# A change to a kernel

A Trainium2 kernel in raw Bass. Each change is traced through the code before it is run; then its result is given, and at the end why.

## The inputs

From the reference program:

~~~python
D_MODEL = 1024
BATCH = 1
SEQ = 256
DEPTH = 2
CHUNK = 64
PLE_DIM = 256
NORM_EPS = 1e-6
A_HEADS = 8
A_KV_HEADS = 2
A_GROUP = A_HEADS // A_KV_HEADS
A_HEAD_DIM = 64
A_WINDOW = 128
A_WINDOW_CHUNKS = A_WINDOW // CHUNK
ROPE_THETA = 10000.0
B_HEADS = 4
B_HEAD_DIM = 128
B_WIDTH = B_HEADS * B_HEAD_DIM
B_CONV = 4
C_WIDTH = 512
C_BLOCKS = 8
C_BLOCK_DIM = C_WIDTH // C_BLOCKS
C_CONV = 4
LRU_C = 8.0
PEER_HEADS = 8
PEER_NKEYS = 128
PEER_EXPERTS = PEER_NKEYS * PEER_NKEYS
PEER_QDIM = 256
PEER_HALF = PEER_QDIM // 2
PEER_TOPK = 16
PEER_TOKEN_BLOCK = 128
A_Q_DIM = A_HEADS * A_HEAD_DIM
A_KV_DIM = A_KV_HEADS * A_HEAD_DIM
IN_SIZES = (A_Q_DIM, A_KV_DIM, A_KV_DIM, 3 * B_WIDTH, B_HEADS, B_HEADS, B_WIDTH, C_WIDTH, C_WIDTH, D_MODEL, D_MODEL, D_MODEL)
IN_COLS = sum(IN_SIZES)
kernel_name = 'hybrid_swa_deltanet_rglru_peer_trunk'
~~~

The reference program's inputs, by name, type and shape:

~~~text
x: float32 [1, 256, 1024]
p: float32 [2, 1, 256, 256]
positions: int32 [1, 256]
norm_mix: float32 [2, 1024]
w_in: float32 [2, 1024, 6920]
attn_sinks: float32 [2, 8]
dn_conv: float32 [2, 4, 1536]
dn_a_log: float32 [2, 4]
dn_dt_bias: float32 [2, 4]
dn_norm: float32 [2, 128]
lru_conv_w: float32 [2, 4, 512]
lru_conv_b: float32 [2, 512]
lru_w_a: float32 [2, 8, 64, 64]
lru_b_a: float32 [2, 512]
lru_w_i: float32 [2, 8, 64, 64]
lru_b_i: float32 [2, 512]
lru_lambda: float32 [2, 512]
w_branch_a: float32 [2, 512, 1024]
w_branch_b: float32 [2, 512, 1024]
w_branch_c: float32 [2, 512, 1024]
w_out: float32 [2, 1024, 1024]
norm_ffn: float32 [2, 1024]
peer_w_q: float32 [2, 1024, 2048]
peer_sub_keys: float32 [2, 8, 2, 128, 128]
peer_u: float32 [2, 16384, 1024]
peer_v: float32 [2, 16384, 1024]
norm_ple: float32 [2, 1024]
ple_w_gate: float32 [2, 1024, 1024]
ple_w_proj: float32 [2, 256, 1024]
norm_final: float32 [1024]
~~~

## The kernel

This version passes the check below. Parts that the changes do not touch are left out, as marked.

~~~python
from contextlib import ExitStack
import numpy as np
import concourse.bass as bass
from concourse import mybir
D_MODEL, SEQ, DEPTH, CHUNK = 1024, 256, 2, 64
A_HEADS, A_KV, A_DH = 8, 2, 64
B_HEADS, B_DH, C_WIDTH = 4, 128, 512
PLE_DIM = 256
HEADS, NKEYS, TOPK = 8, 128, 16
EPS = 1e-6
ROPE_THETA = 10000.0
LRU_C = 8.0
P = 128
KT = D_MODEL // P
MT_ = SEQ // P
RING = 4
HIGHS = 2
STREAM = ([f"bqkv{i}" for i in range(6)] + ["aq0", "aq1", "akv", "cx0", "cx1", "bg0", "bg1"]
# ... lines 19 to 24 left out
NPAIR = len(STREAM)
assert NPAIR % RING == 0
AT = {name: n for n, name in enumerate(STREAM)}
# ... lines 28 to 30 left out
def split_units(pair, unit=0):
    return 2 * (pair - sum(w < pair for w in WHOLE)) + unit + 1
MOVING, _at = {}, 0
for _name, _n in [("norm1", 4), ("ya", 2), ("ob", 2), ("yc", 2), ("mix", 4), ("norm2", 4), ("coef", 64), ("norm3", 4)]:
    MOVING[_name] = _at
# ... lines 36 to 47 stand in the diff
                  ("ba", 4), ("bi", 4), ("lam", 4), ("dnorm", 1), ("sink", A_HEADS), ("alog", B_HEADS),
                  ("dt", B_HEADS), ("wba", KT * 8)]:
# ... lines 50 to 56 stand in the diff
    AX = mybir.AxisListType.X
    ADD, SUB, MUL, MAX = ALU.add, ALU.subtract, ALU.mult, ALU.max
    ctx = ExitStack()
    with ctx:
        start_of = {}
        def sb(name, shape, dt=f32):
            start_of[name] = (nc.sbuf_base + 31) // 32 * 32
            return ctx.enter_context(nc.sbuf_tensor(name, shape, dt))
        def over_(name, shape, dt, under, words=0):
            return nc.alloc_sbuf_tensor_at(name, shape, dt, offset=start_of[under] + 4 * words)
        ring = [sb(f"ring{i}", [P, 2048]) for i in range(RING)]
        low = [over_(f"low{i}", [P, 2048], f32r, f"ring{i}") for i in range(RING)]
        high = [sb(f"high{i}", [P, 2048], f32r) for i in range(HIGHS)]
        h = sb("h", [P, KT, SEQ])
        n = sb("n", [P, KT, SEQ])
        n_low = over_("n_low", [P, KT, SEQ], f32r, "n")
# ... lines 73 to 92 stand in the diff
        def area(at, *shape):
            size = int(np.prod(shape))
            v = big[:, at:at + size]
            if len(shape) == 2:
                v = v.rearrange("p (a b) -> p a b", a=shape[0])
            elif len(shape) == 3:
                v = v.rearrange("p (a b c) -> p a b c", a=shape[0], b=shape[1])
            return v
        def two(b):
            return bank[b][:, :].rearrange("p (u t) -> p u t", u=2)
        def four(b):
            return bank[b][:, :].rearrange("p (u t) -> p u t", u=4)
        ident, ones, tri = c("ident"), c("ones"), c("tri")
# ... lines 106 to 169 left out
        beta = tiny[:, 136:144].rearrange("p (m a) -> p m a", m=2)
        ag = tiny[:, 144:152].rearrange("p (m a) -> p m a", m=2)
        gs = tiny[:, 152:184].rearrange("p (m k a) -> p m k a", m=2, k=4)
        egs = tiny[:, 184:216].rearrange("p (m k a) -> p m k a", m=2, k=4)
# ... lines 174 to 199 stand in the diff
        trig = sem("trig")
        stored = sem("stored")
        stored_out = sem("stored_out")
        class Order:
            def __init__(self, engine, chain):
                self.engine, self.chain, self.n = engine, chain, 0
            def link(self, ins):
                self.n += 1
                ins.then_inc(self.chain, 1)
                self.engine.wait_ge(self.chain, self.n)
# ... lines 210 to 224 stand in the diff
                o.link(nc.vector.tensor_scalar(turns, turns, -12582912.0, None, ADD))
                step1 = 6.28125
                step2 = round((2 * np.pi - step1) * 2 ** 20) / 2 ** 20
                step3 = float(2 * np.pi - step1 - step2)
# ... lines 229 to 238 left out
                nc.vector.tensor_scalar(sin[:, :], sin[:, :], c("sign"), None, MUL).then_inc(setup2, 1)
# ... lines 240 to 249 left out
        with nc.Fori(0, DEPTH) as layer:
            with nc.Block() as block:
                @block.sync
                def _(sync):
# ... lines 254 to 259 stand in the diff
                    with sync.Fori(1, NPAIR // RING) as lap:
                        for i in range(RING):
                            sync.wait_ge(S["used"], (lap - 1) * (2 * RING) + 2 * (i + 1))
                            load(i, layer * NPAIR + lap * RING + i)
                @block.tensor
                def _(pe):
                    mmul = nc.tensor.matmul
                    def arrived(pair, lap=None):
                        i, k = pair % RING, 16 * (pair // RING + 1)
                        pe.wait_ge(slot[i], k if lap is None else lap * 16 + k)
                        return ring[i]
                    def parts(pair, unit, lap=None):
                        k = split_units(pair, unit)
                        pe.wait_ge(S["low_ready"], k if lap is None else lap * (2 * RING) + k)
                        return high[pair % HIGHS], low[pair % RING]
                    def moving(name, step=None):
                        pe.wait_ge(S["x_low"], MOVING[name] + step + 1)
                    def product(dst, w, at, x_high, x_low, first, final, loose=False):
                        w_high, w_low = w[0][:, at:at + P], w[1][:, at:at + P]
                        mmul(dst, w_high, x_high, start=first, stop=False, skip_group_check=loose)
                        mmul(dst, w_high, x_low, start=False, stop=False, skip_group_check=loose)
                        return mmul(dst, w_low, x_high, start=False, stop=final, skip_group_check=loose)
                    def norm_sums(k, b=6):
                        for t in range(KT):
                            if t % 2 == 0:
# ... lines 285 to 293 stand in the diff
                            for t in range(KT):
                                if fresh and not u and t % 2 == 0:
                                    moving(fresh, t // 2)
                                last = product(two(base + use % 2)[:, u, :], w, (u * KT + t) * P,
                                               n_high[:, t, :], n_low[:, t, :], t == 0, t == KT - 1)
                            last.then_inc(S["used"], 1)
                    use = iter(range(27))
# ... lines 301 to 315 left out
                    last.then_inc(S["ba_full"], 1)
                    for name in ("aq0", "aq1", "akv", "cx0"):
                        fill(name)
                    pe.wait_ge(S["pj_free"], 9)
                    for u in range(5):
                        last = mmul(two(4 + u // 2)[:, u % 2, :], c("rot"), z[:, 12 + u, :], start=True, stop=True)
                    last.then_inc(S["rot_full"], 1)
                    for m in range(MT_):
                        last = nc.tensor.transpose(bank[7][:, m * P:(m + 1) * P], z[:, 17, m * P:(m + 1) * P], ident)
                    last.then_inc(S["rot_full"], 1)
                    for name in ("cx1", "bg0", "bg1", "cy0"):
                        fill(name)
                    pe.wait_ge(S["roped"], 1)
                    pe.wait_ge(S["vtok_ready"], 1)
                    for m in range(MT_):
                        for hd in range(A_HEADS):
                            half_ = slice(64 * (hd // 4), 64 * (hd // 4) + 64)
# ... lines 333 to 336 left out
                        last.then_inc(S["scores_full"], 1)
                    fill("cy1")
                    pe.wait_ge(S["l2sq_ready"], 1)
                    pe.wait_ge(S["masked"], 6)
                    for b in range(4):
                        last = mmul(bank[2 + b][:, :], ones, l2[:, 2 * b:2 * b + 2, :], start=True, stop=True)
                    last.then_inc(S["l2_full"], 1)
                    fill("ga0")
                    pe.wait_ge(S["normed"], 1)
                    for hd in range(A_HEADS):
                        last = nc.tensor.transpose(four(6 + hd // 4)[:, hd % 4, :], sc0[:, hd, :], ident)
                    last.then_inc(S["pt_full"], 1)
                    pe.wait_ge(S["normed"], 2)
                    pe.wait_ge(S["l2_root"], 4)
# ... lines 351 to 365 left out
                    for m in range(MT_):
                        chunk = c("chunk")
# ... lines 368 to 435 left out
                    for ch in range(SEQ // CHUNK):
# ... lines 437 to 455 left out
                        last.then_inc(S["o_full"], 1)
                        if ch < 3:
                            for hd, at in heads(m):
                                last = mmul(bank[7][:, at], lo[rows, m, at], vn[rows, at], start=True, stop=True)
                            last.then_inc(S["s_full"], 1)
                        if ch == 0:
                            fill("gc3")
                    pe.wait_ge(S["xc_ready"], 1)
                    pe.wait_ge(S["o_ready"], 4)
# ... lines 465 to 468 left out
                    last.then_inc(S["used"], 2)
                    pe.wait_ge(S["osq_ready"], 1)
                    for k, b in enumerate((7, 2)):
                        last = mmul(bank[b][:, :], ones, osq[:, 2 * k:2 * k + 2, :], start=True, stop=True)
                    last.then_inc(S["osum_full"], 1)
                    y_parts = {"ya": (n_high[:, 0:4, :], n_low[:, 0:4, :]), "ob": (n_high[:, 4:8, :], n_low[:, 4:8, :]),
                               "yc": (yc_high, yc_low)}
                    for q, (name, y) in enumerate((("wa0", "ya"), ("wa1", "ya"), ("wb0", "ob"), ("wb1", "ob"),
                                                   ("wc0", "yc"), ("wc1", "yc"))):
                        moving(y, 1)
                        if q < 2:
                            pe.wait_ge(S["lru_gates"], 8)
                        else:
                            pe.wait_ge(S["br_read"], q - 1)
                        for u in range(2):
# ... lines 484 to 488 left out
                            last.then_inc(S["used"], 1)
                    pe.wait_ge(S["br_read"], 6)
                    for i, b in enumerate((7, 2, 3, 4)):
                        for u in range(2):
# ... lines 493 to 498 left out
                            last.then_inc(S["used"], 1)
# ... lines 500 to 503 left out
                    pe.wait_ge(S["pj_free"], 35)
                    for m in range(MT_):
                        for hs in range(16):
                            b = 2 + (4 * m + hs // 4) % 6
                            if m and hs == 8:
                                pe.wait_ge(S["sub_ready"], 2)
                            last = mmul(four(b)[:, hs % 4, :], qt[:, hs, m * P:(m + 1) * P],
                                        w[:, hs * P:(hs + 1) * P], start=True, stop=True)
# ... lines 512 to 518 stand in the diff
                    pe.wait_ge(S["sub_ready"], 8)
                    for m in range(MT_):
# ... lines 521 to 546 stand in the diff
                                last = product(two(2 + t // 2)[:, t % 2, :], w, (e * KT + t) * P,
                                               n_high[:, at, :], n_low[:, at, :],
# ... lines 549 to 560 stand in the diff
                            norm_sums(3, 2)
                        for k in range(2):
                            at = (t * 2 + k) * P
                            last = mmul(two(PLE_BANKS[t // 2])[:, t % 2, :], w[:, at:at + P], ple[:, k, :],
                                        start=k == 0, stop=k == 1)
                    last.then_inc(S["used"], 2)
# ... lines 567 to 569 left out
                def _(act):
                    A = nc.scalar.activation
                    o = Order(act, S["achain"])
                    def used(units, lap=None):
                        act.wait_ge(S["used"], units if lap is None else lap * (2 * RING) + units)
                    def split(pair, unit, lap=None):
                        if pair in WHOLE or pair >= NPAIR:
                            return
                        if not unit:
                            i, k = pair % RING, 16 * (pair // RING + 1)
                            act.wait_ge(slot[i], k if lap is None else lap * 16 + k)
                        if pair >= HIGHS:
                            used(2 * (pair - HIGHS) + unit + 1, lap)
                        cols = slice(unit * 1024, (unit + 1) * 1024)
                        A(high[pair % HIGHS][:, cols], ring[pair % RING][:, cols], ACT.Copy).then_inc(S["high_ready"], 1)
                    def empty(name, use, out_, func, lap=None, base=0):
                        pair = AT[name]
                        split(pair + HIGHS, 0, lap)
                        used(2 * (pair + 1), lap)
                        A(out_, two(base + use % 2), func).then_inc(S["pj_free"], 1)
                        split(pair + HIGHS, 1, lap)
                    def split_moving(dst, src):
                        A(dst, src, ACT.Copy).then_inc(S["x_high"], 1)
                    def split_n(k, i):
                        act.wait_ge(S["n_ready"], 4 * (k - 1) + i + 1)
                        split_moving(n_high[:, 2 * i:2 * i + 2, :], n[:, 2 * i:2 * i + 2, :])
                    use = iter(range(27))
# ... lines 597 to 600 left out
                    def square(k, i):
                        if k > 1:
                            act.wait_ge(S["h_new"], 4 * (k - 2) + i + 1)
                        A(sq[:, 2 * i:2 * i + 2, :], h[:, 2 * i:2 * i + 2, :], ACT.Square).then_inc(S["squares"], 1)
                    def root(k, b=6):
                        act.wait_ge(S["sums"], k)
                        A(rms, bank[b][:, 0:SEQ], ACT.Sqrt, scale=1.0 / D_MODEL, bias=eps[:, :]).then_inc(S["rms_ready"], 1)
# ... lines 608 to 618 left out
                    for i in range(6):
                        act.wait_ge(S["conv_ready"], i + 1)
# ... lines 621 to 686 left out
                    for k in range(4):
                        A(lt[:, k, :], lr[:, k, :], ACT.Tanh, scale=lrs[:, k:k + 1]).then_inc(S["tanh_ready"], 1)
                    act.wait_ge(S["osum_full"], 1)
                    for k, b in enumerate((7, 2)):
                        A(ors[:, 2 * k:2 * k + 2, :], two(b), ACT.Sqrt, scale=1.0 / B_DH, bias=eps[:, :])\
                            .then_inc(S["o_root"], 1)
                    act.wait_ge(S["tanh_ready"], 4)
                    A(lroot[:, :, :], lt[:, :, :], ACT.Sqrt).then_inc(S["lru_sqrt"], 1)
# ... lines 695 to 697 left out
                    act.wait_ge(S["yb_ready"], 1)
# ... lines 699 to 703 left out
                    act.wait_ge(S["yc_ready"], 1)
# ... lines 705 to 710 left out
                    for half_ in range(2):
                        split(wo0 + half_, 0)
                        split(wo0 + half_, 1)
                        act.wait_ge(S["br_read"], 5 + half_)
# ... lines 715 to 729 left out
                    act.wait_ge(S["sub_full"], 1)
                    for k in range(8):
                        if k == 4:
                            used(2 * (AT["keys"] + 1))
                        A(sub[:, k // 4, (k % 4) * 512:(k % 4 + 1) * 512], bank[2 + k % 6][:, :], ACT.Copy)\
                            .then_inc(S["sub_ready"], 1)
# ... lines 736 to 738 left out
                    def gelus(laps, done):
                        with act.Fori(0, laps) as lap:
                            for i in range(done, done + RING):
                                empty(f"u{i}", 35 + i, act_h[:, bass.ds(lap * (2 * RING) + 2 * i, 2), :],
                                      ACT.Gelu_apprx_tanh, lap)
                    gelus(6, 0)
                    act.wait_ge(S["exp_in"], 1)
                    A(picks[:, :, 2, :], picks[:, :, 2, :], ACT.Exp).then_inc(S["exp_out"], 1)
# ... lines 747 to 789 stand in the diff
                        square(3, i)
                    root(3, 2)
                    for i in range(4):
                        split_n(3, i)
                    split(AT["pg1"], 0)
# ... lines 795 to 798 left out
                def _(pool):
                    TT = nc.gpsimd.tensor_tensor
                    def lower(pair, lap=None):
                        for unit in range(2):
                            k = split_units(pair, unit)
                            pool.wait_ge(S["high_ready"], k if lap is None else lap * (2 * RING) + k)
                            cols = slice(unit * 1024, (unit + 1) * 1024)
                            TT(low[pair % RING][:, cols], ring[pair % RING][:, cols],
                               high[pair % HIGHS][:, cols].bitcast(f32), SUB).then_inc(S["low_ready"], 1)
                    def lower_all(first, end):
                        laps = (end - first) // RING
                        with pool.Fori(0, laps) as lap:
                            for i in range(RING):
                                lower(first + i, lap)
                        for pair in range(first + laps * RING, end):
# ... lines 814 to 827 stand in the diff
                    V = nc.vector
                    o = Order(dve, S["vchain"])
                    TS, TT, STT = V.tensor_scalar, V.tensor_tensor, V.scalar_tensor_tensor
                    def over(ap, count):
                        return ap.unsqueeze(1).to_broadcast([P, count, ap.shape[1]])
                    def along(ap, count):
                        return ap.unsqueeze(2).to_broadcast([P, ap.shape[1], count])
                    def used(name):
                        dve.wait_ge(S["used"], 2 * (AT[name] + 1))
                    def lower(name, step, dst, src, high_):
                        dve.wait_ge(S["x_high"], MOVING[name] + step + 1)
                        TT(dst, src, high_.bitcast(f32), SUB).then_inc(S["x_low"], 1)
# ... lines 840 to 842 left out
                    def normalise(k, weight):
                        dve.wait_ge(S["rms_ready"], k)
                        o.link(V.reciprocal(rstd, rms))
                        for i in range(4):
                            for t in (2 * i, 2 * i + 1):
                                last = STT(n[:, t, :], h[:, t, :], s(weight)[:, t:t + 1], rstd, MUL, MUL)
                            last.then_inc(S["n_ready"], 1)
                        for i in range(4):
                            lower_n(f"norm{k}", i)
                    def conv(dst, src, w, bias=None):
                        units = range(len(src))
                        for u in units:
                            last = TS(dst[u], src[u], w[u][3], None, MUL) if bias is None else \
                                TS(dst[u], src[u], w[u][3], bias[u], MUL, ADD)
                        for tap in (2, 1, 0):
                            o.link(last)
                            back = 3 - tap
# ... lines 860 to 866 stand in the diff
                        us = (2 * i, 2 * i + 1)
                        w = s("bconv")
                        conv([cv[:, u, :] for u in us], [z[:, u, :] for u in us],
                             [[w[:, 4 * u + k:4 * u + k + 1] for k in range(4)] for u in us]).then_inc(S["conv_ready"], 1)
                    dve.wait_ge(S["ba_full"], 1)
# ... lines 872 to 875 left out
                    STT(sa, sp, -1.0, sp, MUL, MAX).then_inc(S["sp_in"], 1)
                    dve.wait_ge(S["sp_exp"], 3)
# ... lines 878 to 892 left out
                    last.then_inc(S["alpha_ready"], 1)
                    dve.wait_ge(S["rot_full"], 1)
# ... lines 895 to 898 left out
                    TT(qk[:, :, :], qk[:, :, :], ropet[:, :, :], ADD).then_inc(S["roped"], 1)
                    scale = float(A_DH) ** -0.5
                    dve.wait_ge(S["scores_full"], 1)
                    for b in range(2):
                        STT(sc0[:, 4 * b:4 * b + 4, :], four(2 + b), scale, over(c("mask0"), 4), MUL, ADD)\
                            .then_inc(S["masked"], 1)
                    dve.wait_ge(S["scores_full"], 2)
                    for b in range(4):
                        STT(sc1[:, 2 * b:2 * b + 2, :], two(4 + b), scale, over(c("mask1"), 2), MUL, ADD)\
                            .then_inc(S["masked"], 1)
                    dve.wait_ge(S["masked"], 6)
# ... lines 910 to 913 left out
                    TT(esink, over(s("sink"), 2), mx, SUB).then_inc(S["rowmax_ready"], 1)
                    dve.wait_ge(S["exps_ready"], 17)
                    o.link(TT(den, den, esink, ADD))
                    o.link(V.reciprocal(den, den))
                    TT(sc0[:, :, :], sc0[:, :, :], along(den[:, 0, :], P), MUL).then_inc(S["normed"], 1)
                    TT(sc1[:, :, :], sc1[:, :, :], along(den[:, 1, :], SEQ), MUL).then_inc(S["normed"], 1)
                    dve.wait_ge(S["l2_root"], 4)
                    o.link(V.reciprocal(l2[:, :, :], l2[:, :, :]))
                    dve.wait_ge(S["silu_ready"], 4)
                    STT(cv[:, 0:4, :], cv[:, 0:4, :], float(B_DH) ** -0.5, l2[:, 0:4, :], MUL, MUL)
                    TT(cv[:, 4:8, :], cv[:, 4:8, :], l2[:, 4:8, :], MUL).then_inc(S["qkn_ready"], 1)
                    dve.wait_ge(S["pv_full"], 1)
# ... lines 926 to 1000 left out
                        V.tensor_copy(vn[rows, :], bank[3 + ch % 2][rows, :]).then_inc(S["vn_ready"], 1)
# ... lines 1002 to 1039 left out
                    for q, name in enumerate(("wa0", "wa1", "wb0", "wb1", "wc0", "wc1")):
                        used(name)
                        for k in range(2):
                            t = 4 * (q % 2) + 2 * k
                            gate = z[:, 30 + 8 * (q // 2) + t:32 + 8 * (q // 2) + t, :]
# ... lines 1045 to 1057 left out
                    for i, bk in enumerate((7, 2, 3, 4)):
                        used(f"wo{i}")
                        TT(h[:, 2 * i:2 * i + 2, :], h[:, 2 * i:2 * i + 2, :], two(bk), ADD).then_inc(S["h_new"], 1)
# ... lines 1061 to 1078 left out
                    dve.wait_ge(S["sub_ready"], 8)
                    iota16 = c("iota")[:, 0:TOPK]
                    shape4 = [P, HEADS, TOPK, TOPK]
                    for m in range(MT_):
# ... lines 1083 to 1091 left out
                        keys_ = topf[:, m, :].rearrange("p (h s k) -> p h s k", s=2, k=TOPK)
# ... lines 1093 to 1103 left out
                        gate = picks[:, m, 2, :].rearrange("p (h k) -> p h k", k=TOPK)
# ... lines 1105 to 1107 left out
                    last.then_inc(S["exp_in"], 1)
                    dve.wait_ge(S["exp_out"], 1)
                    for m in range(MT_):
                        gate = picks[:, m, 2, :].rearrange("p (h k) -> p h k", k=TOPK)
                        o.link(V.tensor_reduce(gsum[:, m, :], gate, AX, ADD))
                        o.link(V.reciprocal(gsum[:, m, :], gsum[:, m, :]))
                        TT(gate, gate, along(gsum[:, m, :], TOPK), MUL).then_inc(S["picks_ready"], 1)
                    dve.wait_ge(S["tr_full"], 1)
                    for m in range(MT_):
# ... lines 1117 to 1142 stand in the diff
                        t = slice(2 * (i % 4), 2 * (i % 4) + 2)
# ... lines 1144 to 1152 stand in the diff
                    normalise(3, "n_ple")
                    used("pp")
                    for i in range(4):
                        dve.wait_ge(S["pj_free"], 100 + i)
                        o.link(TT(mixt, two(PLE_BANKS[i]), z[:, 2 * i:2 * i + 2, :], MUL))
                        last = TT(h[:, 2 * i:2 * i + 2, :], h[:, 2 * i:2 * i + 2, :], mixt, ADD)
                        last.then_inc(S["h_new"], 1)
                        dve.wait_ge(S["h_new"], 9 + i)
            nc.all_engine_barrier(sems_to_clear=layer_sems)
        with nc.Block() as block:
            @block.scalar
            def _(act):
                nc.scalar.activation(sq[:, :, :], h[:, :, :], ACT.Square).then_inc(S["squares"], 1)
                act.wait_ge(S["sums"], 1)
                nc.scalar.activation(rms, bank[2][:, 0:SEQ], ACT.Sqrt, scale=1.0 / D_MODEL, bias=eps[:, :])\
                    .then_inc(S["rms_ready"], 1)
            @block.tensor
            def _(pe):
                pe.wait_ge(S["squares"], 1)
                for t in range(KT):
                    last = nc.tensor.matmul(bank[2][:, 0:SEQ], ones, sq[:, t, :], start=t == 0, stop=t == KT - 1)
                last.then_inc(S["sums"], 1)
            @block.vector
            def _(dve):
                dve.wait_ge(S["rms_ready"], 1)
                nc.vector.reciprocal(rstd, rms).then_inc(S["rstd_ready"], 1)
                dve.wait_ge(S["rstd_ready"], 1)
                for t in range(KT):
                    nc.vector.scalar_tensor_tensor(n[:, t, :], h[:, t, :], c("final")[:, t:t + 1], rstd, MUL, MUL)\
                        .then_inc(S["n_ready"], 1)
            @block.sync
            def _(sync):
                for half_ in range(2):
                    sync.wait_ge(S["n_ready"], 4 * half_ + 4)
                    sync.dma_start(out[:, 4 * half_:4 * half_ + 4, :], n[:, 4 * half_:4 * half_ + 4, :])\
                        .then_inc(stored_out, 16)
                sync.wait_ge(stored_out, 32)
def constants():
    p = np.arange(P)
# ... lines 1192 to 1201 stand in the diff
    put("blk", same)
    put("chunk", np.repeat(chunk[:, None] == np.arange(2)[None, :], P, axis=1))
    levels = []
    for level in range(6):
        size = 1 << level
        levels.append((p[:, None] // (2 * size) == p[None, :] // (2 * size))
                      & (p[:, None] // size % 2 == 0) & (p[None, :] // size % 2 == 1))
    put("level", np.concatenate(levels, 1))
    half = A_DH // 2
    partner = p // A_DH * A_DH + (p + half) % A_DH
    put("rot", p[:, None] == partner[None, :])
    for m, name in enumerate(("mask0", "mask1")):
        q, k = (m * P + p)[:, None] // CHUNK, np.arange((m + 1) * P)[None, :] // CHUNK
        put(name, np.where((k == q) | (k == q - 1), 0.0, -1e30))
# ... lines 1216 to 1222 stand in the diff
def pairs(u):
    return u.reshape(-1, 2, P, 1024).transpose(0, 2, 1, 3).reshape(-1, P, 2048)
def lay_out(x, p, positions, norm_mix, w_in, attn_sinks, dn_conv, dn_a_log, dn_dt_bias, dn_norm, lru_conv_w,
# ... lines 1226 to 1232 stand in the diff
    stream = np.empty((DEPTH * NPAIR, P, 2048), np.float32)
    small = np.zeros((DEPTH, P, NSMALL), np.float32)
    for l in range(DEPTH):
        aq, ak, av, bqkv, bbeta, balpha, bgate, cx, cy, ga, gb, gc = np.split(w_in[l], np.cumsum(sizes)[:-1], axis=1)
        base = l * NPAIR
# ... lines 1238 to 1274 left out
    return {
        "stream": stream,
        "small": small,
        "p": np.ascontiguousarray(p[:, 0].transpose(0, 2, 1).reshape(DEPTH, 2, P, SEQ).transpose(0, 2, 1, 3)),
# ... lines 1279 to 1284 stand in the diff
    from concourse.bass_utils import run_bass_kernel_spmd as _run
    arrays = lay_out(**{k: np.asarray(v) for k, v in inputs.items()})
    nc = _bacc.Bacc("TRN2", target_bir_lowering=False, num_devices=1, dynamic_dma_scratch_size=1024)
# ... lines 1288 to 1294 stand in the diff
~~~

## The check

Each version is built for the chip and then run in the instruction-level simulator with its race detector on. The run must end, and the outputs must be finite and agree with the reference within bounds. A version can fail by a data race, a semaphore race, a deadlock, NaN or inf, wrong values, a read of memory that it has not written, or a refusal by the build. The simulator fills memory that was never written with NaN and refuses most reads of bytes that still belong to an earlier tile.

## Change 1, to the kernel above

~~~diff
--- before.py
+++ after.py
@@ -36,12 +36,17 @@
     _at += _n
 CONST = {}
 _at = 0
-for _name, _n in [("ident", P), ("ones", P), ("tri", P), ("blk", P), ("chunk", 2 * P), ("level", 6 * P),
-                  ("rot", P), ("mask0", P), ("mask1", 2 * P), ("iota", P), ("freq", 1), ("sign", 1),
-                  ("final", KT)]:
+for _name, _n in [("ident", P), ("ones", P), ("iota", P), ("freq", 1), ("sign", 1), ("final", KT)]:
     CONST[_name] = (_at, _at + _n)
     _at += _n
 NCONST = _at
+MIXC = {}
+_at = 0
+for _name, _n in [("tri", P), ("blk", P), ("chunk", 2 * P), ("level", 6 * P), ("rot", P), ("mask0", P),
+                  ("mask1", 2 * P)]:
+    MIXC[_name] = (_at, _at + _n)
+    _at += _n
+NMIXC = _at
 SMALL = {}
 _at = 0
 for _name, _n in [("n_mix", KT), ("n_ffn", KT), ("n_ple", KT), ("bconv", 48), ("cconv", 16), ("cbias", 4),
@@ -50,7 +55,7 @@
     SMALL[_name] = (_at, _at + _n)
     _at += _n
 NSMALL = _at
-def build_trunk(nc, stream, small_in, p_in, x_in, pos_in, const_in, out):
+def build_trunk(nc, stream, small_in, p_in, x_in, pos_in, const_in, mixc_in, out):
     f32, f32r, i32, u32 = mybir.dt.float32, mybir.dt.float32r, mybir.dt.int32, mybir.dt.uint32
     ALU = mybir.AluOpType
     ACT = mybir.ActivationFunctionType
@@ -73,20 +78,19 @@
         n_high = sb("n_high", [P, KT, SEQ], f32r)
         big = sb("big", [P, 32768])
         const = sb("const", [P, NCONST])
+        mixc = sb("mixc", [P, NMIXC])
         small = sb("small", [P, NSMALL])
         ple = sb("ple", [P, 2, SEQ])
         cos = sb("cos", [P, SEQ])
         sin = sb("sin", [P, SEQ])
         tiny = sb("tiny", [P, 320])
         eps = sb("eps", [P, 1])
-        hot1 = over_("hot1", [P, 16, P], f32, "n_high")
-        hot2 = over_("hot2", [P, 16, P], f32, "n")
         picks_ = sb("picks", [P, 6, P])
         route = sb("route", [P, 3, SEQ])
         bank = [ctx.enter_context(nc.psum_tensor(f"bank{i}", [P, 512], f32)) for i in range(8)]
         def c(name):
-            a, b = CONST[name]
-            return const[:, a:b]
+            a, b = CONST[name] if name in CONST else MIXC[name]
+            return (const if name in CONST else mixc)[:, a:b]
         def s(name):
             a, b = SMALL[name]
             return small[:, a:b]
@@ -174,26 +178,30 @@
         bg_ = tiny[:, 216:224].rearrange("p (m a) -> p m a", m=2)
         nea = tiny[:, 224:228]
         lrs = tiny[:, 228:232]
+        HALF = NKEYS // 2
         GROUPS = SEQ // 4
-        GATE_BANKS = (6, 7, 0, 1)
+        hot1 = [mixc[:, b * 768:b * 768 + 512].rearrange("p (k i) -> p k i", k=4) for b in range(2)]
+        hot2 = [mixc[:, b * 768 + 512:(b + 1) * 768].rearrange("p (k j) -> p k j", k=4) for b in range(2)]
+        assert 2 * 768 <= NMIXC
         PLE_BANKS = (6, 7, 0, 1)
         def sem(name):
             return ctx.enter_context(nc.semaphore(name))
         slot = [sem(f"slot{i}") for i in range(RING)]
         names = """
-            small_in used low_ready x_low squares sums pj_free ba_full rot_full roped vtok_ready
-            scores_full l2sq_ready masked l2_full normed pt_full l2_root pt_ready pv_full alpha_ready
-            g_full ya_ready gcb_full bb_full qkn_ready g_dif kk_full dec_exp qk_full level_ready m_ready
-            x_full x_ready qkd_ready p_full silu_ready tok_full tok_ready w_full w_ready qg_ready s_ready
-            vn_full o_ready vn_ready o_full s_full xc_ready osq_ready osum_full lru_gates br_read
-            sub_ready sub_full picks_ready tr_full hot1_ready hot2_ready coef_ready gates_full achain
-            high_ready x_high n_ready h_new rms_ready conv_ready sp_in sp_exp rowmax_ready exps_ready
-            g_exp dif_ready tanh_ready o_root lru_sqrt yb_ready yc_ready exp_in exp_out route_ready
-            distance ones_ready vchain rstd_ready""".split()
+            small_in used low_ready x_low squares sums hot_ready gates_full pj_free ba_full rot_full
+            roped vtok_ready scores_full l2sq_ready masked l2_full normed pt_full l2_root pt_ready
+            pv_full alpha_ready g_full ya_ready gcb_full bb_full qkn_ready g_dif kk_full dec_exp qk_full
+            level_ready m_ready x_full x_ready qkd_ready p_full silu_ready tok_full tok_ready w_full
+            w_ready qg_ready s_ready vn_full o_ready vn_ready o_full s_full xc_ready osq_ready osum_full
+            lru_gates br_read sub_ready sub_full picks_ready tr_full achain high_ready x_high n_ready
+            h_new rms_ready conv_ready sp_in sp_exp rowmax_ready exps_ready g_exp dif_ready tanh_ready
+            o_root lru_sqrt yb_ready yc_ready exp_in exp_out coef_ready vchain route_ready ones_ready
+            rstd_ready""".split()
         S = {name: sem(name) for name in names}
         layer_sems = range(slot[0].num, S[names[-1]].num + 1)
         assert len(layer_sems) == RING + len(names)
         io = sem("io")
+        x_ready0 = sem("x_ready0")
         setup = sem("setup")
         setup2 = sem("setup2")
         angle = sem("angle")
@@ -210,15 +218,15 @@
         with nc.Block() as block:
             @block.sync
             def _(sync):
+                sync.dma_start(area(0, 256).bitcast(i32), pos_in.partition_broadcast(P)).then_inc(io, 16)
                 sync.dma_start(const[:, :], const_in).then_inc(io, 16)
-                sync.dma_start(h[:, :, :], x_in).then_inc(io, 16)
-                sync.dma_start(area(0, 256).bitcast(i32), pos_in.partition_broadcast(P)).then_inc(io, 16)
-                sync.wait_ge(io, 48)
+                sync.dma_start(h[:, :, :], x_in).then_inc(x_ready0, 16)
+                sync.wait_ge(x_ready0, 16)
             @block.vector
             def _(dve):
                 o = Order(dve, setup)
                 ang, turns, rest, cosr = area(256, 256), area(512, 256), area(768, 256), area(1024, 256)
-                dve.wait_ge(io, 48)
+                dve.wait_ge(io, 32)
                 o.link(nc.vector.tensor_copy(turns, area(0, 256).bitcast(i32)))
                 o.link(nc.vector.tensor_scalar(ang, turns, c("freq"), None, MUL))
                 o.link(nc.vector.tensor_scalar(turns, ang, float(1 / (2 * np.pi)), 12582912.0, MUL, ADD))
@@ -254,6 +262,7 @@
                     def load(i, pair):
                         sync.dma_start(ring[i][:, :], stream[pair]).then_inc(slot[i], 16)
                     sync.dma_start(small[:, :], small_in[layer]).then_inc(S["small_in"], 16)
+                    sync.dma_start(mixc[:, :], mixc_in).then_inc(S["small_in"], 16)
                     sync.dma_start(ple[:, :, :], p_in[layer]).then_inc(S["small_in"], 16)
                     for i in range(RING):
                         load(i, layer * NPAIR + i)
@@ -285,9 +294,17 @@
                                 pe.wait_ge(S["squares"], 4 * (k - 1) + t // 2 + 1)
                             last = mmul(bank[b][:, 0:SEQ], ones, sq[:, t, :], start=t == 0, stop=t == KT - 1)
                         last.then_inc(S["sums"], 1)
-                    def project(name, use, lap=None, fresh=None, base=0):
+                    def gates(b, group):
+                        pe.wait_ge(S["hot_ready"], group + 1)
+                        for k in range(4):
+                            last = mmul(bank[6 + b][:, k * HALF:(k + 1) * HALF], hot1[b][:, k, :], hot2[b][:, k, :],
+                                        start=True, stop=True)
+                        last.then_inc(S["gates_full"], 1)
+                    def project(name, use, lap=None, fresh=None, base=0, group=None):
                         pair = AT[name]
                         for u in range(2):
+                            if group is not None:
+                                gates(u, group + u)
                             w = parts(pair, u, lap)
                             if use >= 2 and not u:
                                 pe.wait_ge(S["pj_free"], use - 1 if lap is None else lap * RING + (use - 1))
@@ -512,7 +529,7 @@
                         if m == 0:
                             last.then_inc(S["sub_full"], 1)
                     last.then_inc(S["used"], 2)
-                    with pe.Fori(0, 64 // RING) as lap:
+                    with pe.Fori(0, 7) as lap:
                         for i in range(RING):
                             project(f"u{i}", 35 + i, lap)
                     pe.wait_ge(S["picks_ready"], 2)
@@ -521,26 +538,19 @@
                         for k in range(3):
                             last = nc.tensor.transpose(four(6 + m)[:, k, :], picks[:, m, k, :], ident)
                     last.then_inc(S["tr_full"], 1)
-                    pe.wait_ge(S["pj_free"], 99)
-                    def gates(g, at, after=None):
-                        pe.wait_ge(S["hot1_ready"], at + 1)
-                        pe.wait_ge(S["hot2_ready"], at + 1)
-                        if after is not None:
-                            pe.wait_ge(S["coef_ready"], after)
-                        for k in range(4):
-                            last = mmul(four(GATE_BANKS[g])[:, k, :], hot1[:, 4 * g + k, :], hot2[:, 4 * g + k, :],
-                                        start=True, stop=True)
-                        last.then_inc(S["gates_full"], 1)
-                    for g in range(4):
-                        gates(g, g)
-                    with pe.Fori(0, GROUPS // 4 - 1) as it:
-                        for g in range(4):
-                            gates(g, it * 4 + (4 + g), it * 4 + (g + 1))
-                    def values(pair, lap=None, first=False, final=False):
-                        v = pair - AT["v0"]
+                    for i in range(28, 32):
+                        project(f"u{i}", 35 + i)
+                    with pe.Fori(0, 8) as lap:
+                        for i in range(RING):
+                            project(f"u{32 + i}", 67 + i, lap, group=lap * (2 * RING) + 2 * i)
+                    def values(v, lap=None, first=False, final=False, group=None):
+                        pair = AT["v0"] + v
                         k = MOVING["coef"] + v + 1
-                        pe.wait_ge(S["x_low"], k if lap is None else lap * RING + k)
                         for e in range(2):
+                            if group is not None:
+                                gates(e, group + e)
+                            if not e:
+                                pe.wait_ge(S["x_low"], k if lap is None else lap * RING + k)
                             w = parts(pair, e, lap)
                             at = 2 * (v % 4) + e
                             for t in range(KT):
@@ -549,12 +559,15 @@
                                                first and not e and t % 2 == 0, final and e == 1, loose=True)
                             last.then_inc(S["used"], 1)
                     for v in range(4):
-                        values(AT["v0"] + v, first=not v)
-                    with pe.Fori(0, 64 // RING - 2) as lap:
+                        values(v, first=not v, group=GROUPS + 2 * v)
+                    with pe.Fori(0, 7) as lap:
                         for v in range(4, 8):
-                            values(AT["v0"] + v, lap)
+                            values(v, lap, group=lap * (2 * RING) + (GROUPS + 2 * v))
+                    with pe.Fori(0, 7) as lap:
+                        for v in range(32, 36):
+                            values(v, lap)
                     for v in range(60, 64):
-                        values(AT["v0"] + v, final=v == 63)
+                        values(v, final=v == 63)
                     w = arrived(AT["pp"])
                     for t in range(KT):
                         if t == KT // 2:
@@ -747,43 +760,33 @@
                     gelus(2, 24)
                     act.wait_ge(S["picks_ready"], 2)
                     gelus(8, 32)
-                    act.wait_ge(S["route_ready"], 1)
-                    def distances(g, token):
-                        for k in range(4):
-                            last = A(hot2[:, 4 * g + k, :], c("iota"), ACT.Square, scale=-1.0,
-                                     bias=route[:, 1, bass.ds(token + k, 1)])
-                        last.then_inc(S["distance"], 1)
-                    def second(g, group):
-                        act.wait_ge(S["distance"], group + 1)
-                        four_ = hot2[:, 4 * g:4 * g + 4, :]
-                        A(four_, four_, ACT.Relu, scale=-1.0, bias=ones[:, 0:1]).then_inc(S["hot2_ready"], 1)
-                    for g in range(4):
-                        distances(g, 4 * g)
-                        if g:
-                            second(g - 1, g - 1)
-                    with act.Fori(0, GROUPS // 4 - 1) as it:
-                        for g in range(4):
-                            act.wait_ge(S["gates_full"], it * 4 + (g + 1))
-                            distances(g, it * 16 + (16 + 4 * g))
-                            second((g + 3) % 4, it * 4 + (g + 3))
-                    second(3, GROUPS - 1)
                     act.wait_ge(S["coef_ready"], GROUPS)
                     def coefs(i, lap=None):
                         src = act_h[:, 2 * i:2 * i + 2, :] if lap is None else \
                             act_h[:, bass.ds(lap * (2 * RING) + 2 * i, 2), :]
                         at = 2 * (i % 4)
                         split_moving(n_high[:, at:at + 2, :], src)
+                    def coefs_and_v(i, lap=None):
+                        split(AT["v0"] + i, 0, lap)
+                        coefs(i, lap)
+                        split(AT["v0"] + i, 1, lap)
                     for i in range(2):
                         coefs(i)
-                    with act.Fori(0, 60 // RING) as lap:
+                    with act.Fori(0, 7) as lap:
                         for i in range(2, 6):
-                            split(AT["v0"] + i, 0, lap)
-                            coefs(i, lap)
-                            split(AT["v0"] + i, 1, lap)
+                            coefs_and_v(i, lap)
+                    for i in range(30, 32):
+                        coefs_and_v(i)
+                    split(AT["v32"], 0)
+                    split(AT["v32"], 1)
+                    act.wait_ge(S["coef_ready"], 2 * GROUPS)
+                    coefs(32)
+                    coefs_and_v(33)
+                    with act.Fori(0, 7) as lap:
+                        for i in range(34, 38):
+                            coefs_and_v(i, lap)
                     for i in range(62, 64):
-                        split(AT["v0"] + i, 0)
-                        coefs(i)
-                        split(AT["v0"] + i, 1)
+                        coefs_and_v(i)
                     split(AT["pg0"], 0)
                     split(AT["pg0"], 1)
                     for i in range(4):
@@ -814,14 +817,7 @@
                             lower(pair)
                     lower_all(0, AT["lru"])
                     lower_all(AT["lru"] + 1, AT["keys"])
-                    lower_all(AT["u0"], AT["v0"] + HIGHS)
-                    with pool.Fori(0, GROUPS // 4) as it:
-                        for g in range(4):
-                            pool.wait_ge(S["ones_ready"], it * 4 + (g + 1))
-                            hot = hot1[:, 4 * g:4 * g + 4, :]
-                            gate = route[:, 2, bass.ds(it * 16 + 4 * g, 4)].unsqueeze(2).to_broadcast([P, 4, P])
-                            TT(hot, hot, gate, MUL).then_inc(S["hot1_ready"], 1)
-                    lower_all(AT["v0"] + HIGHS, AT["pp"])
+                    lower_all(AT["u0"], AT["pp"])
                     lower_all(AT["pg0"], NPAIR)
                 @block.vector
                 def _(dve):
@@ -860,7 +856,7 @@
                             for u in units:
                                 last = STT(dst[u][:, back:], src[u][:, :SEQ - back], w[u][tap], dst[u][:, back:], MUL, ADD)
                         return last
-                    dve.wait_ge(S["small_in"], 32)
+                    dve.wait_ge(S["small_in"], 48)
                     normalise(1, "n_mix")
                     for i in range(6):
                         dve.wait_ge(S["pj_free"], i + 1)
@@ -1117,26 +1113,30 @@
                         last = V.tensor_copy(route[:, :, m * P:(m + 1) * P], four(6 + m)[:, 0:3, :])
                     last.then_inc(S["route_ready"], 1)
                     dve.wait_ge(S["route_ready"], 1)
-                    dve.wait_ge(S["pj_free"], 99)
                     by_token = act_h[:, :, :].rearrange("p j t -> p t j")
-                    def first(g, token):
-                        keys_ = route[:, 0, bass.ds(token, 4)].unsqueeze(2).to_broadcast([P, 4, P])
-                        TT(hot1[:, 4 * g:4 * g + 4, :], keys_, over(c("iota"), 4), ALU.is_equal)\
-                            .then_inc(S["ones_ready"], 1)
-                    def coefficients(g, group):
+                    iota = c("iota")
+                    def key(k, token, count):
+                        return route[:, k, bass.ds(token, 4)].unsqueeze(2).to_broadcast([P, 4, count])
+                    def hot(b, half_, group, token):
+                        TT(hot1[b], key(0, token, P), over(iota, 4), ALU.is_equal).then_inc(S["ones_ready"], 1)
+                        TT(hot2[b], key(1, token, HALF), over(iota[:, half_ * HALF:(half_ + 1) * HALF], 4), ALU.is_equal)
+                        dve.wait_ge(S["ones_ready"], group + 1)
+                        TT(hot1[b], hot1[b], key(2, token, P), MUL).then_inc(S["hot_ready"], 1)
+                    def coefficients(b, half_, group, token):
                         dve.wait_ge(S["gates_full"], group + 1)
-                        acts = by_token[:, bass.ds(group * 4, 4), :]
-                        TT(acts, four(GATE_BANKS[g]), acts, MUL).then_inc(S["coef_ready"], 1)
-                    for g in range(3):
-                        first(g, 4 * g)
-                    with dve.Fori(0, GROUPS // 4 - 1) as it:
-                        for g in range(4):
-                            coefficients(g, it * 4 + g)
-                            first((g + 3) % 4, it * 16 + 4 * (g + 3))
-                    for g in range(4):
-                        coefficients(g, GROUPS - 4 + g)
-                        if g == 0:
-                            first(3, SEQ - 4)
+                        acts = by_token[:, bass.ds(token, 4), half_ * HALF:(half_ + 1) * HALF]
+                        TT(acts, bank[6 + b][:, 0:4 * HALF].rearrange("p (k j) -> p k j", k=4), acts, MUL)\
+                            .then_inc(S["coef_ready"], 1)
+                    for b in range(2):
+                        hot(b, 0, b, 4 * b)
+                    dve.wait_ge(S["pj_free"], 67)
+                    with dve.Fori(0, GROUPS // 2 - 1) as it:
+                        for b in range(2):
+                            coefficients(b, 0, it * 2 + b, it * 8 + 4 * b)
+                            hot(b, 0, it * 2 + (2 + b), it * 8 + (8 + 4 * b))
+                    for b in range(2):
+                        coefficients(b, 0, GROUPS - 2 + b, SEQ - 8 + 4 * b)
+                        hot(b, 1, GROUPS + b, 4 * b)
                     def coef_low(i, lap=None):
                         src = act_h[:, 2 * i:2 * i + 2, :] if lap is None else \
                             act_h[:, bass.ds(lap * (2 * RING) + 2 * i, 2), :]
@@ -1144,9 +1144,28 @@
                         k = MOVING["coef"] + i + 1
                         dve.wait_ge(S["x_high"], k if lap is None else lap * RING + k)
                         TT(n_low[:, t, :], src, n_high[:, t, :].bitcast(f32), SUB).then_inc(S["x_low"], 1)
-                    with dve.Fori(0, 64 // RING) as lap:
+                    for i in range(2):
+                        coef_low(i)
+                    dve.wait_ge(S["pj_free"], 99)
+                    with dve.Fori(0, 7) as lap:
                         for i in range(4):
+                            for b in range(2):
+                                g = 2 * i + b
+                                coefficients(b, 1, lap * 8 + (GROUPS + g), lap * 32 + 4 * g)
+                                hot(b, 1, lap * 8 + (GROUPS + g + 2), lap * 32 + (4 * g + 8))
+                            coef_low(i + 2, lap)
+                    for i in range(4):
+                        for b in range(2):
+                            g = 56 + 2 * i + b
+                            coefficients(b, 1, GROUPS + g, 4 * g)
+                            if g + 2 < GROUPS:
+                                hot(b, 1, GROUPS + g + 2, 4 * g + 8)
+                        coef_low(28 + i + 2)
+                    with dve.Fori(0, 7) as lap:
+                        for i in range(34, 38):
                             coef_low(i, lap)
+                    for i in range(62, 64):
+                        coef_low(i)
                     used("v63")
                     for i in range(4):
                         TT(h[:, 2 * i:2 * i + 2, :], h[:, 2 * i:2 * i + 2, :], two(2 + i), ADD).then_inc(S["h_new"], 1)
@@ -1192,10 +1211,10 @@
     f = np.float32
     chunk = p // CHUNK
     same = chunk[:, None] == chunk[None, :]
-    out = np.zeros((P, NCONST), f)
+    out, mixc = np.zeros((P, NCONST), f), np.zeros((P, NMIXC), f)
     def put(name, value):
-        a, b = CONST[name]
-        out[:, a:b] = value
+        a, b = CONST[name] if name in CONST else MIXC[name]
+        (out if name in CONST else mixc)[:, a:b] = value
     put("ident", np.eye(P))
     put("ones", 1.0)
     put("tri", same & (p[:, None] <= p[None, :]))
@@ -1216,7 +1235,7 @@
     put("iota", p[None, :])
     put("freq", (ROPE_THETA ** (-np.arange(half, dtype=f) / f(half))).astype(f)[p % half][:, None])
     put("sign", np.where(p % A_DH < half, -1.0, 1.0)[:, None])
-    return out
+    return out, mixc
 def units(w):
     k, m = w.shape
     return w.reshape(k // P, P, m // P, P).transpose(2, 1, 0, 3)
@@ -1226,7 +1245,7 @@
             lru_conv_b, lru_w_a, lru_b_a, lru_w_i, lru_b_i, lru_lambda, w_branch_a, w_branch_b, w_branch_c,
             w_out, norm_ffn, peer_w_q, peer_sub_keys, peer_u, peer_v, norm_ple, ple_w_gate, ple_w_proj,
             norm_final):
-    const = constants()
+    const, mixc = constants()
     const[:, slice(*CONST["final"])] = norm_final.reshape(KT, P).T
     order = np.concatenate([np.arange(hd * A_DH, (hd + 1) * A_DH) for i in range(4) for hd in (i, 4 + i)])
     sizes = [512, 128, 128, 1536, 4, 4, 512, 512, 512, 1024, 1024, 1024]
@@ -1279,6 +1298,7 @@
         "x": np.ascontiguousarray(x[0].T.reshape(KT, P, SEQ).transpose(1, 0, 2)),
         "positions": np.ascontiguousarray(positions[0]),
         "const": const,
+        "mixc": mixc,
     }
 def kernel(**inputs):
     import concourse.bacc as _bacc
@@ -1288,7 +1308,8 @@
     aps = {name: nc.dram_tensor(f"in_{name}", a.shape, mybir.dt.from_np(a.dtype), kind="ExternalInput").ap()
            for name, a in arrays.items()}
     out = nc.dram_tensor("out", (P, KT, SEQ), mybir.dt.float32, kind="ExternalOutput").ap()
-    build_trunk(nc, aps["stream"], aps["small"], aps["p"], aps["x"], aps["positions"], aps["const"], out)
+    build_trunk(nc, aps["stream"], aps["small"], aps["p"], aps["x"], aps["positions"], aps["const"],
+                aps["mixc"], out)
     r = _run(nc, [{f"in_{k}": v for k, v in arrays.items()}], core_ids=[0])
     got = r.results[0]["out"]
     return np.ascontiguousarray(got.transpose(2, 1, 0).reshape(1, SEQ, D_MODEL))
~~~

### Trace

1. Hunks in order.
- `CONST` is split; `MIXC` and `NMIXC` are new, and the signature gains `mixc_in`.
- SBUF: `mixc` is added; the 16-token `hot1`/`hot2` over `n_high`/`n` go.
- New `hot1[b]` and `hot2[b]` are views of `mixc`; `HALF` = 64.
- Semaphores: `hot_ready` and `x_ready0` arrive; `hot1_ready`, `hot2_ready` and `distance` go.
- Setup: positions and const increment `io` (32), `h` increments `x_ready0`.
- Sync loads `mixc` every layer on `small_in`.
- PE: `gates(b, group)` into banks 6 and 7, interleaved in u32..u63 and v0..v31.
- ACT: the distance work goes; coefs 0..31 follow `coef_ready` 64, the rest follow 128.
- Pool: a single `lower_all(AT["u0"], AT["pp"])`.
- DVE: `small_in` 48; `hot`, `coefficients` and `coef_low` are interleaved.
- Host: `constants` returns two arrays.

2. Space and shapes. `NMIXC` = 128+128+256+768+128+128+256 = 1792 words, exactly what leaves `const`, so the SBUF total does not grow. `hot1[b]` takes 512 words as [4,128] and `hot2[b]` 256 as [4,64]; two sets need 1536, under 1792. Each matmul in `gates` gives [128,64], and four fill 256 words of a 512-word bank. `coefficients` reads one PSUM operand and one SBUF operand, which is legal for VectorE.

3. Is setup still ordered? The vector block reads positions and `c("freq")` after `wait_ge(io, 32)`, the sum of the two DMAs on `io`. `h` has its own semaphore, and sync waits 16 on it before its block ends. A full count of 16 per DMA means all the data landed, as the Trainium skill's DMA page states. Closed.

4. Are `mixc` constants read before arrival? Three DMAs add 48 to `small_in`, and DVE waits 48 before `normalise(1, ...)`. PE's printed uses, such as `c("rot")`, follow projections that need `x_low`, which DVE produces after that wait. Hidden uses are not printed. The reload in layer 1 follows `nc.all_engine_barrier`.

5. Does `hot` overwrite mix constants still in use? The first `hot` comes after `tr_full`, incremented by a PE instruction behind all the mixing matmuls. Matmuls complete in program order, and the printed mask reads on DVE stand ahead of its own `dve.wait_ge(S["masked"], 6)`. That covers the printed readers.

6. Inside `hot`: `TT(hot1[b], ...)` increments `ones_ready`, then `hot2[b]` is written, then `dve.wait_ge(S["ones_ready"], group + 1)` guards the in-place multiply. That multiply increments `hot_ready`, so PE sees `hot2[b]` only through a later DVE instruction. The VectorE queue is strict FIFO, and the page describes a drain between operations, with the warning that this is no fence for a same-engine read. Here the reader is PE, behind the last operation's completion increment, and the one same-engine read-after-write has its own wait. No fault.

7. Half 0 by hand. DVE fills groups 0 and 1, then waits `pj_free` 67, which is u31 emptied (36+31). PE's u32 runs `gates(0, 0)` on `hot_ready` 1 and `gates(1, 1)` on 2. DVE's `it` = 0 waits `gates_full` 1, reads bank 6, then writes group 2 into set 0; PE's u33 needs `hot_ready` 3. At `it` = 15 the groups are 30, 31 read and 32, 33 filled. At `it` = 30 they are 60, 61 and 62, 63. The tail reads 62 and 63 and fills 64 and 65. PE's laps give group `lap * 8 + 2 * i + u`, 0 to 63. Reuse of bank 6 for group g+2 waits on `hot_ready` g+3, which follows the read of group g on DVE. Consistent.

8. Can the u part lock up? PE runs u0..u27, then waits `picks_ready` 2. ACT's exponent follows u23, so DVE can reach `picks_ready`. PE then transposes and runs u28..u31, which need nothing later from DVE. No cycle here.

9. Start of half 1. `coef_ready` is 64 after the half 0 tail, so ACT issues `coefs(0)` and `coefs(1)`; DVE does `coef_low(0)` and `coef_low(1)`. PE's v0 runs `gates(0, 64)` on `hot_ready` 65. DVE lap 0, i = 0 takes groups 64 and 65, fills 66 and 67, then `coef_low(2)`. ACT's `coefs(2)` needs `used` for v0 unit 0, already reachable. Lap 3, i = 1 takes groups 90 and 91, then `coef_low(15)`, where ACT needs v13 unit 0. Lap 6, i = 3 takes groups 118 and 119 and `coef_low(29)`. The `n_high` slot of step i is rewritten only after `used` for v(i-2), beyond v(i-4).

10. Is the unrolled tail as sound? DVE runs:
`for i in range(4): ... coefficients(b, 1, GROUPS + g, 4 * g) ... coef_low(28 + i + 2)` with `g = 56 + 2 * i + b`.
- i = 0: groups 120, 121; `coef_ready` 122; `coef_low(30)`.
- i = 1: groups 122, 123; `coef_ready` 124; `coef_low(31)`.
- i = 2: groups 124, 125; `coef_ready` 126; `coef_low(32)`.
- i = 3: groups 126, 127; `coef_ready` 128; `coef_low(33)`.

11. What does `coef_low(32)` wait for? `dve.wait_ge(S["x_high"], k)` with k = `MOVING["coef"]` + 33. That value comes from ACT's `coefs(32)`, and ACT's order is: coefs 30 and 31, `split(AT["v32"], 0)`, `split(AT["v32"], 1)`, `act.wait_ge(S["coef_ready"], 2 * GROUPS)`, then `coefs(32)`. So ACT needs `coef_ready` 128.

12. Can anything else lift either count? `coef_ready` is incremented only in `coefficients`, once per call, on DVE: 126 calls precede `coef_low(32)`. The two missing calls stand behind it in DVE's own stream. `x_high` rises through ACT's `split_moving`; with coefs 0..31 issued it stands at `MOVING["coef"]` + 32, the running total that `MOVING` encodes. DVE waits for ACT's `coefs(32)` while ACT waits for DVE's groups 126 and 127. Nothing in the timing changes this.

13. Remaining places. Pool's single loop covers 128 pairs in 32 laps, with high counts in the order ACT makes them. PE's v loops cover 0..3, 4..31, 32..59 and 60..63. PLE writes banks 6 and 7 after v63, whose `x_low` follows the last coefficients. The `layer_sems` assertion still spans `slot0` to `rstd_ready`, with `x_ready0` outside. No earlier fault shows.

14. Weighing: steps 2 to 9 leave no certain fault before the tail. Steps 10 to 12 give a cycle met on every schedule in layer 0, between DVE at `coef_low(32)` and ACT at `coef_ready` 128; PE and Pool then starve. The run is expected to stop there without ending.

Verdict before the run: it deadlocks (chance of passing: 3 in 100).

### Result

The version deadlocked.

~~~text
DeadlockException: Deadlock detected!
simulate(): machine quiescent with 11 timeline(s) still parked — deadlock:
  Core 0: ACT waits for DVE, DVE waits for ACT.
  The program has branches, so an instruction said to be still to come may never run.
  Core 0: ACT is stuck at I-5811 (Activation, kernel.py:605): coef_ready (Sem183) is 126 and must be >= 128. DVE I-6888 (TensorTensor, kernel.py:1128) adds 1 on each pass of its loop, and DVE is stuck in that loop at I-7334; 19 more instructions would add to it.
  Core 0: DVE is stuck at I-7334 (TensorTensor, kernel.py:1146): x_high (Sem165) is 50 and must be >= 51. ACT I-4976 (Activation, kernel.py:605) adds 1 on each pass of its loop, and ACT is stuck in that loop at I-5811; 37 more instructions would add to it.
  Core 0: SP is stuck at I-7549 (FusedRegOps, just before kernel.py:263): used (Sem105) is 286 and must be >= 288. PE I-269 (Matmult, kernel.py:290) adds 1 on each pass of its loop, and PE is stuck in that loop at I-7557; 156 more instructions wo
~~~

## Trying a fix

Steps 10 to 12 found it. ACT's line shows `coef_ready` 126 short of 128; DVE's line shows `x_high` 50 short of 51, which is `coef_low(32)`. The repair must run groups 126 and 127 before `coef_low(32)` and `coef_low(33)`, leaving ACT's necessary wait alone.

~~~diff
--- before.py
+++ after.py
@@ -1161,5 +1161,8 @@
                             if g + 2 < GROUPS:
                                 hot(b, 1, GROUPS + g + 2, 4 * g + 8)
-                        coef_low(28 + i + 2)
+                        if i < 2:
+                            coef_low(28 + i + 2)
+                    for i in range(32, 34):
+                        coef_low(i)
                     with dve.Fori(0, 7) as lap:
                         for i in range(34, 38):
~~~

Groups 126 and 127 need only v31, whose `x_low` comes from `coef_low(31)`, still inside the loop. `coef_ready` then reaches 128, ACT issues `coefs(32)`, and DVE follows with steps 32 and 33 in ACT's order. Totals stay 64 steps and 128 groups, and no space changes. The remaining risk is a fault in the later v laps, the PLE part or layer 1, which the stop hid; the printed counts there agree. Chance of passing: 88 in 100.

The patched version passed the check.

The patched version passed: the run ends, with no race reported and values within bounds, through the later v laps, the PLE part and layer 1; it was not run on a chip. The patch cures the fault, since groups 126 and 127 now stand ahead of `coef_low(32)` on VectorE. It gives up no overlap that could have happened, because steps 32 and 33 need all 128 groups in any case. No other printed place needs mending.

## Why change 1 failed

The rule comes from the code: two in-order streams must not each wait for an increment that stands behind the other's wait. Before the change, VectorE issued all `coefficients` calls ahead of the first `coef_low`, so ACT's single wait for `coef_ready` could always be met. The Trainium skill's page on debugging hangs lists unsatisfiable semaphore waits as a cause, so a chip would hang too (not run).

The trace in hindsight. The forecast before the run was right and by the real cause; steps 10 to 12 decided it. Step 8's order of the exponent and the picks, the constant readers of steps 4 and 5 and step 13's stream order rest partly on left-out lines. The failing run had got past setup and half 0 up to this tail. The patched version, which changes only the tail, passed, so the simulator found no fault in what steps 3 to 9 and 13 cover.

To carry over. When a software-pipelined loop with a lead is unrolled at its end, check each tail step that runs ahead against any whole-phase wait in the partner engine's stream: here step 32 needed all 128 groups, while VectorE's stream held only 126 before it.
